# A change to a kernel

A Trainium2 kernel in raw Bass. Each change is traced through the code before it is run; then its result is given, and at the end why.

## The inputs

From the reference program:

~~~python
D_MODEL = 1024
BATCH = 1
SEQ = 1024
DEPTH = 1
DEC_BATCH = 8
DEC_SEQ = 1
PAST_LEN = 2048
PAGE_SIZE = 128
RW_HEADS = 8
RW_HEAD = 64
RW_WIDTH = RW_HEADS * RW_HEAD
DECAY_LORA = 64
AAA_LORA = 64
GATE_LORA = 128
RW_COLS = 3 * RW_WIDTH + DECAY_LORA + AAA_LORA + GATE_LORA
RW_GN_EPS = 1e-5 * RW_HEAD * RW_HEAD
DA_HEADS = 4
DA_QK = 64
DA_V = 2 * DA_QK
DA_QK_WIDTH = 2 * DA_HEADS * DA_QK
DA_V_WIDTH = DA_HEADS * DA_V
DA_COLS = 2 * DA_QK_WIDTH + DA_V_WIDTH
GATE_COLS = 2 * D_MODEL
IN_COLS = RW_COLS + DA_COLS + GATE_COLS
D_FF = 128 * ((8 * D_MODEL // 3 + 127) // 128)
ROPE_THETA = 10000.0
Q_BLOCK = 128
NORM_EPS = 1e-6
F32 = jnp.float32
kernel_name = "rwkv7_diffattn_macaron_hybrid_step"
~~~

The reference program's inputs, by name, type and shape:

~~~text
x_prompt: float32 [1, 1024, 1024]
x_sample: float32 [8, 1, 1024]
cache_k: float32 [1, 160, 128, 8, 64]
cache_v: float32 [1, 160, 128, 4, 128]
state_wkv: float32 [1, 8, 8, 64, 64]
state_shift: float32 [1, 8, 1792]
page_table: int32 [8, 16]
ffn1_norm: float32 [1, 1024]
ffn1_up: float32 [1, 1024, 5632]
ffn1_down: float32 [1, 2816, 1024]
mix_norm: float32 [1, 1024]
w_in: float32 [1, 1024, 5376]
gate_bias: float32 [1, 2048]
rw_mu: float32 [1, 1792]
rw_w0: float32 [1, 512]
rw_w2: float32 [1, 64, 512]
rw_a0: float32 [1, 512]
rw_a2: float32 [1, 64, 512]
rw_g2: float32 [1, 128, 512]
rw_k_k: float32 [1, 512]
rw_k_a: float32 [1, 512]
rw_r_k: float32 [1, 8, 64]
rw_ln_w: float32 [1, 512]
rw_ln_b: float32 [1, 512]
da_lq1: float32 [1, 64]
da_lk1: float32 [1, 64]
da_lq2: float32 [1, 64]
da_lk2: float32 [1, 64]
da_subln: float32 [1, 512]
w_proj_a: float32 [1, 512, 1024]
w_proj_b: float32 [1, 512, 1024]
w_out: float32 [1, 1024, 1024]
ffn2_norm: float32 [1, 1024]
ffn2_up: float32 [1, 1024, 5632]
ffn2_down: float32 [1, 2816, 1024]
final_norm: float32 [1024]
~~~

## The kernel

This version passes the check below. Parts that the changes do not touch are left out, as marked.

~~~python
import concourse.bass as bass
from concourse import mybir
from concourse.alu_op_type import AluOpType as ALU
from contextlib import ExitStack
import math
import numpy as np
F32 = mybir.dt.float32
F32R = mybir.dt.float32r
I32 = mybir.dt.int32
ACT = mybir.ActivationFunctionType
AX = mybir.AxisListType.X
ds = bass.ds
P = 128
D = 1024
KT = D // P
NP = 1024
NS = 8
NT = NP + NS
NCH = 3
CH = NT // NCH
# ... lines 21 to 25 left out
HP = 4
QT0, VT0, GT0 = ZT, ZT + 2 * HP, ZT + 3 * HP
GT = 2 * KT
C = 128
# ... lines 30 to 45 left out
for _name, _n in PARAMS:
    ROW[_name] = NROWS
    NROWS += _n
ROW["lambda"] = NROWS
NROWS += 2
CONST_COLS = [("ident", 128), ("ones", 128), ("block_ones", 128), ("top_ones", 128), ("bottom_ones", 128),
              ("causal", 128), ("ident_stack", 64), ("strict_neg", 128), ("strict", 128), ("incl", 128),
              ("pair_ts_neg", 128), ("pair_st", 128)] + [(f"level{l}", 128) for l in range(LEVELS)]
LOOP_CONSTS = "strict_neg"
CONST_AT = {}
NCONST = 0
for _name, _n in CONST_COLS:
    CONST_AT[_name] = NCONST
    NCONST += _n
def shape_constants():
    table = np.zeros((P, NCONST), np.float32)
    r = np.arange(P)
    def put(name, a):
        table[:, CONST_AT[name]:CONST_AT[name] + a.shape[1]] = a
    put("ident", np.eye(P))
    put("ones", np.ones((P, P)))
    put("block_ones", (r[:, None] // 64 == r[None, :] // 64) * 1.0)
    put("top_ones", (r[:, None] < 64) * np.ones((P, P)))
    put("bottom_ones", (r[:, None] >= 64) * np.ones((P, P)))
    put("causal", np.where(r[None, :] <= r[:, None], 0.0, -1e30))
    put("ident_stack", (r[:, None] % 64 == np.arange(64)[None, :]) * 1.0)
    s, t = r[:, None], r[None, :]
    put("strict_neg", (s < t) * -1.0)
    put("strict", (s < t) * 1.0)
    put("incl", (s <= t) * 1.0)
    put("pair_ts_neg", ((s // 2 == t // 2) & (s > t)) * -1.0)
    put("pair_st", ((s // 2 == t // 2) & (s < t)) * 1.0)
    for l in range(LEVELS):
        half = 2 << l
        put(f"level{l}", ((s // (2 * half) == t // (2 * half)) & (s // half % 2 == 0) & (t // half % 2 == 1)) * 1.0)
    pos = np.concatenate([np.arange(NP), np.full(NS, PAGES * PAGE)]).astype(np.float32)
    inv = (np.float32(10000.0) ** (-np.arange(32, dtype=np.float32) / np.float32(32))).astype(np.float32)
    ang = (pos[None, :] * inv[r % 32][:, None]).astype(np.float32)
    sign = np.where(r % 64 < 32, 1.0, -1.0).astype(np.float32)[:, None]
    rot = np.stack([np.cos(ang), np.sin(ang) * sign], 1).astype(np.float32)
    fresh = np.broadcast_to((np.arange(NP) % C != MID).astype(np.float32), (P, NP)).copy()
    return table, rot, fresh
# ... lines 88 to 94 stand in the diff
                 for h, u in enumerate(PREP_AT) for part in range(4) for j in range(1 if part == 2 else 3)])
NSIDE = len(SIDE)
SIDE_AT = {}
for _i, _piece in enumerate(SIDE):
    SIDE_AT[_piece[2:]] = _i + 1
LINES = [
    [("x_loaded0", 16), ("k_back", 16)], [("x_loaded1", 16), ("q_back", 16)], [("x_loaded2", 16), ("cum_back0", 16)],
    [("x_loaded3", 16), ("cum_back1", 16)], [("x_loaded4", 16), ("state_loaded", 16 * NS)],
    [("x_loaded5", 16), ("g2_loaded", 16)], [("x_loaded6", 16), ("gd_back", 16)], [("x_loaded7", 16), ("lora_loaded", 32)],
    [("x_saved", 16 * KT), ("gate_saved0", 8 * GT)], [("params_loaded2", 16 * len(PARAMS)), ("gate_saved1", 8 * GT)],
# ... lines 105 to 112 stand in the diff
    [("x_squared", 9), ("lam_exp", 1), ("z_act", 2), ("s_exp", 2), ("osum_moved", NS), ("ck_r_moved0", NC), ("yb_high", HP)],
    [("rstd_moved", 3), ("kk_scaled", HP), ("o_sq", HP), ("ck_u_moved0", NC), ("merge_high", KT)],
    [("kk_sq", HP), ("ck_y_out", NC), ("y_moved1", 4)], [("o_root", 1)],
    [("tok_clear", 1), ("par_moved", 2), ("lam_prod", 1), ("x_scaled", 9), ("rope_done", 8), ("z_place", ZT), ("neg_max", 32),
     ("ck_lt", 16), ("row_diag", 5 * HP), ("yb_full", HP), ("merge_full", KT), ("y_moved0", 5)],
    [("x_low", 9), ("vsam_made", HP), ("z_last", ZT), ("w_ready", 32), ("ck_l_read", 16), ("state_new", HP), ("yb_split", HP),
     ("merged", KT)],
    [("ksam_made", 1), ("s_self_prod", 1), ("s_max_part", 1), ("s_shifted", 2), ("s_sum_part", 1),
     ("s_weights", 2), ("o_sample", NS), ("o_mean", 1), ("ck_x", 16), ("wkv_made", 1), ("y_centred", HP)],
    [("q_diag", NS), ("w_hi_moved", 16), ("ck_ak", 16), ("y_var", HP)],
    [("wsam_made", HP), ("ck_arb", 16), ("bonus_prod", HP)], [("run_made", HP), ("ck_x_level", 80), ("y_final", HP)],
    [("kk_made", HP), ("ck_y_level", 96), ("ya_split", HP), ("merge_a_free", KT)], [("z_mixed", ZT), ("ck_r_moved1", NC)],
    [("norm_inverse", HP), ("ck_u_moved1", NC)],
    [("x_trans", 18), ("kv_trans", 16), ("scores_done", 32), ("ck_gram", 24), ("rows_made", HP), ("o_spread", HP), ("y_trans", 9)],
    [("par_trans", 1), ("rstd_rows", 2), ("lam_sums", 1), ("s_sum", 1),
     ("o_sums", 1), ("wkv_trans", 1), ("y_sum", HP), ("tok_summed", 1)],
    [("side_made", NSIDE), ("w_trans_lo", 32), ("ck_tok", 24), ("y_sq_sum", HP)],
    [("w_trans_hi", 16), ("ck_t1", 96), ("bonus_sum", HP)],
    [("o_done", 32), ("ck_d", 96), ("g_made", HP), ("merge_a", KT)],
    [("value_used", 32), ("ck_r", 16)], [("osum_trans", NS), ("ck_u", 16)],
    [("z_diff", ZT), ("ck_mask", 96)], [("b_made", HP), ("ck_at", NC)], [("kp_made", HP), ("ck_bt", NC)],
    [("s_max_all", 1), ("ck_kt", NC)],
]
PRIMED = {
    "vector": ["w_split0", "w_split1", "psum_free0", "psum_free1"],
    "tensor": ["unit_done0", "unit_done1"],
}
class Events(dict):
    def __init__(self, nc, ctx):
        super().__init__()
        self.nc, self.ctx, self.base = nc, ctx, {}
        for line in LINES:
            shared, total = self.make(line[0][0]), 0
            for name, n in line:
                self[name], self.base[name] = shared, total
                total += n
        for names in PRIMED.values():
            self.base.update((name, 1) for name in names)
    def prime(self, eng, engine):
        for name in PRIMED[engine]:
            eng.sem_inc(self[name], 1)
    def make(self, name):
# ... lines 155 to 158 left out
    def at(self, name, n):
        return self[name], n + self.base.get(name, 0)
def build(nc, A):
    ctx = ExitStack()
    with ctx:
        ev = Events(nc, ctx)
# ... lines 165 to 167 left out
        def at(name, cols, offset=None, dt=F32):
            if offset is None:
                offset = place[0]
                place[0] = (place[0] + cols * 4 + 31) // 32 * 32
            return nc.alloc_sbuf_tensor_at(name, [P, cols], dt, offset=offset)
        stg = [at(f"w_stage{s}", KT * P)[:, :].rearrange("p (k n) -> p k n", n=P) for s in range(2)]
        whi = [at(f"w_hi{s}", KT * P, dt=F32R)[:, :].rearrange("p (k n) -> p k n", n=P) for s in range(2)]
        wlo = [at(f"w_lo{s}", KT * P, dt=F32R)[:, :].rearrange("p (k n) -> p k n", n=P) for s in range(2)]
# ... lines 176 to 212 left out
        X = tiles("x_res", 0, KT)
# ... lines 214 to 267 left out
        LTs, btm, Xs, Ys, T1s, arbs = [per_head(C, 2) for _ in range(6)]
        akx = [work(HP * 2 * C).rearrange("p (h a t) -> p h a t", h=HP, a=2) for _ in range(2)]
        ar = [work(HP * 2 * C).rearrange("p (h a t) -> p h a t", h=HP, a=2) for _ in range(2)]
        bts, kts = [per_head(C, 2) for _ in range(2)]
        vtok, ktok, btok = per_head(C, 3)
        Pinv, = per_head(C, 1)
        Pb, = per_head(C + 1, 1)
        Rs, Us = [work(2 * HP * 64).rearrange("p (x h j) -> p x h j", x=2, h=HP) for _ in range(2)]
# ... lines 276 to 289 left out
        x_save = nc.dram_tensor("x_save", (KT, P, NT), F32).ap()
        g_save = nc.dram_tensor("gate_save", (GT, P, NT), F32).ap()
        q_save, k_save, r_save, v_save, kk_save, b_save, kp_save, cum_save = [
            nc.dram_tensor(name + "_save", (HP, P, NT), F32).ap()
# ... lines 294 to 298 left out
        def ch3(a):
            return a.rearrange("p (c n) -> p c n", c=NCH)
# ... lines 301 to 320 left out
        def side_of(n):
            return [(i,) + piece[1:] for i, piece in enumerate(SIDE) if piece[0] == n]
# ... lines 323 to 337 left out
        def loop(eng, n, body, end=False):
            if n - end > 0:
                with eng.Fori(0, n - end) as i:
# ... lines 341 to 349 left out
        halves = (slice(0, 64), slice(64, 128))
# ... lines 351 to 367 left out
        R_PS, U_PS = [[ps4(b + x) for x in range(2)] for b in (6, 2)]
        DS_PS = ps4(4)
        Y_PS = [ps4(5, 0, C), ps4(0, 0, C)]
# ... lines 371 to 374 left out
        def _(sp):
# ... lines 376 to 385 left out
            def ffn_loads(first, up, down, done=0):
                for j0, n in GROUPS:
                    with sp.Fori(0 if j0 else done, n) as i:
# ... lines 389 to 391 left out
                    with sp.Fori(0, KT // 2) as i:
# ... lines 393 to 395 left out
            def w_loads(first, name, tile, n):
                with sp.Fori(0, n // 2) as i:
# ... lines 398 to 408 left out
            sp.wait_ge(*ev.at("pages_loaded", 16))
# ... lines 410 to 442 left out
            sp.wait_ge(*ev.at("state_stored", 16 * NS))
            with sp.Fori(0, KT // 2) as i:
# ... lines 445 to 456 left out
        def _(pool):
            for name, n in PARAMS[HP:]:
                pool.dma_start(prow[ROW[name]:ROW[name] + n, :], rows(name)).then_inc(ev["params_loaded2"], 16)
            for i, name in enumerate(("da_lq1", "da_lq2", "da_lk1", "da_lk2")):
# ... lines 461 to 463 left out
            pool.dma_start(ptab[:, :], A["page_table"].rearrange("(a b) n -> a (b n)", a=1))\
                .then_inc(ev["pages_loaded"], 16)
            for k in range(KT):
                pool.wait_ge(*ev.at(f"psum_free{k % 2}", LAST1 + k // 2 + 1))
                pool.dma_start(x_save[k], X[:, k, :]).then_inc(ev["x_saved"], 16)
# ... lines 469 to 497 left out
            for n in range(UNITS):
# ... lines 499 to 509 left out
                for h in range(HP):
                    if PREP_AT[h] + 4 == n:
# ... lines 512 to 522 left out
                if n == 16:
                    pool.wait_ge(*ev.at("side_moved", SIDE_AT["z_rows", 0, 0]))
                    pool.dma_start(A["shift_prompt"][0].rearrange("b (m p) -> (b m) p", p=P), zrow[0:ZT, :])\
                        .then_inc(ev["z_rows_stored"], 16)
                    pool.dma_start(A["shift_sample"][0].rearrange("b (m p) -> (b m) p", p=P), zrow[ZT:9 * ZT, :])\
                        .then_inc(ev["z_rows_stored"], 16)
            pool.wait_ge(*ev.at("s_max_part", 1))
            nc.gpsimd.partition_all_reduce(smax, smaxp, P, bass.bass_isa.ReduceOp.max).then_inc(ev["s_max_all"], 1)
            pool.dma_start(masks, A["const_table"][:, CONST_AT[LOOP_CONSTS]:NCONST]).then_inc(ev["masks_loaded"], 16)
# ... lines 532 to 535 left out
            pool.wait_ge(*ev.at("z_stored1", 16 * ring_before(ZT + 1)))
            pool.wait_ge(*ev.at("z_rows_stored", 32))
            for dst, src, done in ((KKn, kk_save, "kk_back"), (Bf, b_save, "b_back"), (Kf, kp_save, "kp_back"),
                                   (Rf, r_save, "r_back"), (Vf, v_save, "v_back")):
                for h in range(HP):
                    pool.dma_start(dst[:, h, :], src[h]).then_inc(ev[done], 16)
            def products(c):
                now = slice(c * C, (c + 1) * C)
                pool.wait_ge(*ev.at("ck_p", 2 * c + 2))
                if c >= 2:
                    pool.wait_ge(*ev.at("ck_y", c - 1))
                nc.gpsimd.tensor_tensor(ar[c % 2][:, :, 0, :], KKn[:, :, now], Pb[:, :, 0:C], ALU.mult).then_inc(ev["ck_at"], 1)
                nc.gpsimd.tensor_tensor(bts[c % 2], Bf[:, :, now], Pinv, ALU.mult).then_inc(ev["ck_bt"], 1)
                nc.gpsimd.tensor_tensor(kts[c % 2], Kf[:, :, now], Pinv, ALU.mult).then_inc(ev["ck_kt"], 1)
                nc.gpsimd.tensor_tensor(ar[c % 2][:, :, 1, :], Rf[:, :, now], Pb[:, :, 1:C + 1], ALU.mult).then_inc(ev["ck_rt"], 1)
            for done in ("kk_back", "b_back", "kp_back", "r_back"):
                pool.wait_ge(*ev.at(done, 16 * HP))
            pool.wait_ge(*ev.at("masks_loaded", 16))
            pool.wait_ge(*ev.at("o_sums", 1))
            products(0)
            for c in range(NC):
                for l in range(LEVELS):
                    for x in range(2):
                        if l == 0:
                            pool.wait_ge(*ev.at("ck_lt", 2 * c + x + 1))
                        else:
                            pool.wait_ge(*ev.at("ck_t1", level(c, l - 1, x)))
                        nc.gpsimd.tensor_tensor(btm[x], LTs[x], over_heads(K(f"level{l}")), ALU.mult).then_inc(ev["ck_mask"], 1)
                    if l == 0:
                        for x in range(2):
                            nc.gpsimd.tensor_tensor(Ys[x], LTs[x], over_heads(K("pair_st")), ALU.mult).then_inc(ev["ck_y_pair"], 1)
                        for x in range(2):
                            pool.wait_ge(*ev.at("ck_y_pair", 2 * c + x + 1))
                            nc.gpsimd.tensor_tensor(Ys[x], Ys[x], over_heads(K("ident")), ALU.add).then_inc(ev["ck_y_first"], 1)
                    if l == 2 and c + 1 < NC:
                        products(c + 1)
            pool.wait_ge(*ev.at("wkv_made", 1))
            pool.dma_start(A["wkv_prompt"][0, 0].rearrange("(h two) i j -> i h two j", two=2),
                           wfin[0:64].rearrange("i h (two j) -> i h two j", two=2)).then_inc(ev["wkv_stored"], 16)
            pool.wait_ge(*ev.at("state_new", HP))
            for b in range(NS):
                pool.dma_start(A["wkv_sample"][0, b].rearrange("(h two) i j -> (two i) h j", two=2), St[:, :, b, :])\
                    .then_inc(ev["state_stored"], 16)
# ... lines 579 to 594 stand in the diff
        @block.scalar
        def _(act):
            sc = nc.scalar
            def split(s, c):
                act.wait_ge(*ev.at(f"w_loaded{s}", (c + 1) * 32))
                act.wait_ge(*ev.at(f"unit_done{s}", c))
                sc.activation(whi[s], stg[s], ACT.Copy).then_inc(ev[f"w_high{s}"], 1)
            for name, n in PARAMS[0:HP]:
                act.dma_start(prow[ROW[name]:ROW[name] + n, :], rows(name)).then_inc(ev["params_loaded"], 16)
            act.dma_start(srow[0:NS * ZT, :], A["state_shift"][0].rearrange("b (m p) -> (b m) p", p=P))\
                .then_inc(ev["params_loaded"], 16)
            for t in range(10):
                n = P if t < 8 else NS
                if t < 9:
                    for half in range(2):
                        act.wait_ge(*ev.at("x_trans", 2 * t + half + 1))
                        sc.activation(X[:, 4 * half:4 * half + 4, t * P:t * P + n],
                                      PS[:, 6 + half, 0:4 * n].rearrange("p (k n) -> p k n", k=4), ACT.Copy)\
                            .then_inc(ev[f"x_moved{half}"], 1)
                if t:
                    b = slice((t - 1) * P, (t - 1) * P + (P if t < 9 else NS))
                    act.wait_ge(*ev.at("x_scaled", t))
                    sc.activation(H[0][:, :, b], turned(t - 1), ACT.Copy).then_inc(ev["x_high"], 1)
                if t < 9:
                    if t >= 2:
                        act.wait_ge(*ev.at("x_squared", t - 1))
                    else:
                        act.wait_ge(*ev.at("tok_clear", 1))
                    sc.activation(xsq[t % 2][0:n, :], xin[0:n, t, :], ACT.Square, accum_out=tok[0:n, t:t + 1])\
                        .then_inc(ev["x_squared"], 1)
                if t in (2, 3):
                    split(t - 2, 0)
            act.wait_ge(*ev.at("tok_mean", 1))
            sc.activation(tok, tok, ACT.Sqrt).then_inc(ev["tok_root"], 1)
            act.wait_ge(*ev.at("rstd_rows", 1))
            for half in range(2):
                sc.activation(rstd[:, 512 * half:512 * half + 512], PS[:, 6 + half, :], ACT.Copy).then_inc(ev["rstd_moved"], 1)
            act.wait_ge(*ev.at("rstd_rows", 2))
            sc.activation(rstd[:, NP:NT], PS[:, 6, 0:NS], ACT.Copy).then_inc(ev["rstd_moved"], 1)
            def x_final(m, k, c):
                name, acc = NORMS[m]
                act.wait_ge(*ev.at(f"psum_free{k % 2}", c + 1))
                if m < 2:
                    sc.activation(H[0][:, k, :], X[:, k, :], ACT.Copy, scale=param(name, k)).then_inc(ev["h_high"], 1)
                if k >= 3:
                    act.wait_ge(*ev.at("sq_added", m * (KT - 1) + k - 2))
                sc.activation(T[:, k % 2, :] if k else acc, X[:, k, :], ACT.Square).then_inc(ev["sq_made"], 1)
                if m == 2:
                    sc.activation(X[:, k, :], X[:, k, :], ACT.Copy, scale=param(name, k)).then_inc(ev["y_scaled"], 1)
# ... lines 644 to 647 left out
            def ffn(first, pairs, m):
                for gi, (j0, n) in enumerate(GROUPS):
# ... lines 650 to 663 left out
                    with act.Fori(1 if gi == 0 else 0, n) as i:
# ... lines 665 to 752 left out
            for n in range(UNITS):
# ... lines 754 to 764 left out
                for h in range(HP):
                    if PREP_AT[h] == n:
                        squares(h)
                    if PREP_AT[h] + 4 == n:
# ... lines 769 to 771 left out
                for h in range(HP):
                    if PREP_AT[h] + 1 == n:
# ... lines 774 to 830 left out
            for c in range(NC):
                move(c, 0, vtok)
# ... lines 833 to 843 left out
                sc.activation(Rs[:, 0], R_PS[0], ACT.Copy).then_inc(ev["ck_r_moved0"], 1)
                act.wait_ge(*ev.at("ck_u", 2 * c + 1))
                sc.activation(Us[:, 0], U_PS[0], ACT.Copy, scale=-1.0).then_inc(ev["ck_u_moved0"], 1)
                act.wait_ge(*ev.at("ck_y", c + 1))
                for x in range(2):
                    last = sc.activation(CUM[halves[x], :, c * C:(c + 1) * C], Y_PS[x][halves[x]], ACT.Copy)
# ... lines 850 to 857 left out
            act.wait_ge(*ev.at("wkv_stored", 16))
# ... lines 859 to 883 left out
        def _(dve):
# ... lines 885 to 888 left out
            def split(s, c):
                dve.wait_ge(*ev.at(f"w_high{s}", c + 1))
                in_turn(v.tensor_tensor(wlo[s], stg[s], whi[s].bitcast(F32), ALU.subtract).then_inc(ev[f"w_split{s}"], 1))
# ... lines 892 to 903 left out
            for t in range(10):
                n = P if t < 8 else NS
                if t < 9:
                    dve.wait_ge(*ev.at("x_moved1", t + 1))
                    in_turn(v.tensor_tensor(turned(t), X[:, :, t * P:t * P + n],
# ... lines 909 to 921 left out
            def x_final(m, k):
                name, acc = NORMS[m]
                if m < 2:
                    dve.wait_ge(*ev.at("h_high", m * KT + k + 1))
                    in_turn(v.scalar_tensor_tensor(H[1][:, k, :], X[:, k, :], param(name, k), H[0][:, k, :].bitcast(F32),
# ... lines 927 to 936 left out
            def ffn(first, pairs, m):
                for gi, (j0, n) in enumerate(GROUPS):
# ... lines 939 to 956 left out
                    with dve.Fori(1 if gi == 0 else 0, n) as i:
# ... lines 958 to 960 left out
                    def down(i, m=None):
                        for s in range(2):
# ... lines 963 to 966 left out
                            xm = flat(X[:, ds(k, 1), :])
# ... lines 968 to 971 left out
                    if gi < len(GROUPS) - 1:
                        with dve.Fori(0, KT // 2) as i:
# ... lines 974 to 987 left out
            for u in range(3 * HP):
                s, h = u % 2, u % HP
                split((u + 1) % 2, AT_QK + (u + 1) // 2)
                if u == 0:
# ... lines 992 to 995 left out
                    dve.wait_ge(*ev.at("x_saved", 16 * KT))
# ... lines 997 to 1058 left out
            for n in range(UNITS):
# ... lines 1060 to 1088 left out
                for h in range(HP):
                    if PREP_AT[h] == n:
                        decay_sums(h)
                    if PREP_AT[h] + 1 == n:
                        inverse_norms(h)
                    if PREP_AT[h] + 3 == n:
# ... lines 1095 to 1169 left out
            dve.wait_ge(*ev.at("masks_loaded", 16))
            eye = over_heads(K("ident"))
            both = K("strict", 2 * C).rearrange("p (a t) -> p a t", a=2).unsqueeze(1).broadcast_to([P, HP, 2, C])
            for c in range(NC):
# ... lines 1174 to 1180 left out
                for x in range(2):
                    in_turn(v.tensor_tensor(akx[x], AK_PS[x].rearrange("p h (a t) -> p h a t", a=2), both, ALU.mult)
                            .then_inc(ev["ck_ak"], 1))
                dve.wait_ge(*ev.at("ck_gram", 3 * c + 3))
                for x in range(2):
                    in_turn(v.tensor_tensor(arbs[x], ABR_PS[x], over_heads(K("incl")), ALU.mult).then_inc(ev["ck_arb"], 1))
# ... lines 1187 to 1193 left out
                in_turn(v.tensor_copy(Rs[:, 1], R_PS[1]).then_inc(ev["ck_r_moved1"], 1))
                dve.wait_ge(*ev.at("ck_u", 2 * c + 2))
                in_turn(v.tensor_scalar(Us[:, 1], U_PS[1], -1.0, None, ALU.mult).then_inc(ev["ck_u_moved1"], 1))
# ... lines 1197 to 1207 left out
            for h in range(HP):
                for n, vec in enumerate((KKn[:, h, NP:NT], wsam[:, h, :], Bf[:, h, NP:NT], Kf[:, h, NP:NT], Rf[:, h, NP:NT])):
# ... lines 1210 to 1227 left out
                dve.wait_ge(*ev.at("ya_high", h))
                in_turn(v.scalar_tensor_tensor(ch3(t0), dense[0], -1.0 / 64, ch3(y), ALU.mult, ALU.add).then_inc(ev["y_centred"], 1))
                dve.wait_ge(*ev.at("y_sq_sum", h + 1))
                in_turn(v.tensor_scalar(ch3(rstd), dense[1], 1.0 / 64, GN_EPS, ALU.mult, ALU.add).then_inc(ev["y_var"], 1))
                in_turn(v.scalar_tensor_tensor(t1, Rf[:, h, :], param("rw_r_k", h), Kf[:, h, :], ALU.mult, ALU.mult)\
                    .then_inc(ev["bonus_prod"], 1))
                dve.wait_ge(*ev.at("y_root", h + 1))
                in_turn(v.reciprocal(rstd, rstd))
                in_turn(v.scalar_tensor_tensor(t0, t0, param("rw_ln_w", h), rstd, ALU.mult, ALU.mult))
                dve.wait_ge(*ev.at("bonus_sum", h + 1))
                in_turn(v.tensor_tensor(ch3(t1), ch3(Vf[:, h, :]), dense[0], ALU.mult))
                in_turn(v.scalar_tensor_tensor(t0, t0, param("rw_ln_b", h), t1, ALU.add, ALU.add))
                dve.wait_ge(*ev.at("g_made", h + 1))
                in_turn(v.tensor_tensor(ch3(t0), ch3(t0), dense[1], ALU.mult).then_inc(ev["y_final"], 1))
                dve.wait_ge(*ev.at("ya_high", h + 1))
                in_turn(v.tensor_tensor(YA[1][:, h, :], t0, YA[0][:, h, :].bitcast(F32), ALU.subtract).then_inc(ev["ya_split"], 1))
                in_turn(v.tensor_copy(small[:, 62:63], param("lambda", 0)))
                in_turn(v.tensor_copy(small[:, 63:64], param("lambda", 0)))
            for h in range(HP + 1):
                if h < HP:
                    dve.wait_ge(*ev.at("o_spread", h + 1))
                    in_turn(v.scalar_tensor_tensor(ch3(T[:, h % 2, :]), ch3(Q[:, h, :]), param("da_subln", h), dense[h % 2],
                                                   ALU.mult, ALU.mult).then_inc(ev["yb_full"], 1))
                if h:
                    dve.wait_ge(*ev.at("yb_high", h))
                    in_turn(v.tensor_tensor(YB[1][:, h - 1, :], T[:, (h - 1) % 2, :], YB[0][:, h - 1, :].bitcast(F32), ALU.subtract)\
                        .then_inc(ev["yb_split"], 1))
            split(0, AT_MERGE)
            def merge(i, end):
                for s in range(2):
                    split(1 - s, i + (AT_MERGE + s))
                    dve.wait_ge(*ev.at(f"gates_back{s}", i * 32 + 32))
                    m = i * 2 + s
                    ga, gb = gring[:, s, 0, :], gring[:, s, 1, :]
                    dve.wait_ge(*ev.at("merge_high", m))
                    dve.wait_ge(*ev.at("merge_a", m + 1))
                    in_turn(v.tensor_tensor(ch3(T[:, 0, :]), ch3(ga), dense[0], ALU.mult).then_inc(ev["merge_a_free"], 1))
                    dve.wait_ge(*ev.at(f"unit_done{s}", i + (AT_MERGE + 1)))
                    in_turn(v.tensor_tensor(ch3(T[:, 1, :]), ch3(gb), dense[1], ALU.mult).then_inc(ev[f"psum_free{s}"], 1))
                    dve.wait_ge(*ev.at(f"psum_free{s}", i + (AT_MERGE + 1)))
                    in_turn(v.tensor_tensor(T[:, 0, :], T[:, 0, :], T[:, 1, :], ALU.add).then_inc(ev["merge_full"], 1))
                    dve.wait_ge(*ev.at("merge_high", m + 1))
# ... lines 1270 to 1279 stand in the diff
            ffn(AT_FFN2, FT, 2)
            dve.wait_ge(*ev.at("tok_summed", 1))
            in_turn(v.tensor_scalar(tok[:, 0:8], PS[:, 6, 0:8], 1.0 / D, EPS, ALU.mult, ALU.add).then_inc(ev["tok_mean"], 1))
            in_turn(v.tensor_scalar(tok[0:NS, 8:9], PS[0:NS, 6, 8:9], 1.0 / D, EPS, ALU.mult, ALU.add)\
                .then_inc(ev["tok_mean"], 1))
            dve.wait_ge(*ev.at("tok_root", 2))
            in_turn(v.reciprocal(tok, tok).then_inc(ev["tok_done"], 1))
            dve.wait_ge(*ev.at("tok_done", 2))
            for t in range(0, 9, 2):
                n = P if t < 8 else NS
                dve.wait_ge(*ev.at("y_trans", t + 1))
                if t >= 4:
                    dve.wait_ge(*ev.at(f"y_stored{t % 4}", 16 * (t // 4)))
                b = 1024 * (t % 3)
                in_turn(v.tensor_scalar(yout[t % 4][0:n, :], PSf[0:n, b:b + 1024], tok[0:n, t:t + 1], None, ALU.mult)\
                    .then_inc(ev["y_moved0"], 1))
        @block.tensor
        def _(pe):
            ev.prime(pe, "tensor")
            mm = nc.tensor.matmul
            def product(s, R, nk, k0=0, w0=0, norm=None, pairs=None, sides=(), ready=None):
                for k in range(nk):
                    for piece in sides:
                        if piece[1] == k:
                            side_piece(*piece)
                    if ready is not None:
                        pe.wait_ge(*ev.at(ready, k + 1))
                    if norm is not None:
                        pe.wait_ge(*ev.at("h_ready", norm * KT + k + 1))
                        if k == 5:
# ... lines 1310 to 1317 stand in the diff
            def unit(s, c, R, nk=KT, norm=None, pairs=None, sides=(), ready=None):
                pe.wait_ge(*ev.at(f"w_split{s}", c + 1))
                pe.wait_ge(*ev.at(f"psum_free{s}", c))
                product(s, R, nk, 0, s, norm, pairs, sides, ready).then_inc(ev[f"unit_done{s}"], 1)
            def norm_sum(m):
                pe.wait_ge(*ev.at("sq_added", (m + 1) * (KT - 1)))
                pe.wait_ge(*ev.at("psum_free1", (AT_QK, AT_FFN2)[m]))
                column_sums(1, K("ones"), NORMS[m][1]).then_inc(ev["sq_summed"], 1)
            def first_units(c, m):
                unit(0, c, H, norm=m)
                pe.wait_ge(*ev.at("mean_made", m + 1))
                unit(1, c, H)
            def column_sums(s, what, src):
                for j in range(NCH):
                    last = mm(dense[s][:, j], what, src[:, j * CH:(j + 1) * CH], start=True, stop=True)
                return last
            def turn_x(t):
                n = P if t < 8 else NS
                pe.wait_ge(*ev.at(f"x_loaded{t}", 16))
                for half in range(2):
                    if t:
                        pe.wait_ge(*ev.at(f"x_moved{half}", t))
                    for k in range(4):
                        at = (4 * half + k) * P
                        last = nc.tensor.transpose(PS[:, 6 + half, k * n:(k + 1) * n], xin[0:n, t, at:at + P],
                                                   K("ident")[0:n, 0:n])
                    last.then_inc(ev["x_trans"], 1)
            def third(s, j):
                for k in range(KT):
                    for n, (w, r) in enumerate(((whi, H[0]), (whi, H[1]), (wlo, H[0]))):
                        last = mm(dense[s][:, j], w[s][:, k, :], r[:, k, j * CH:(j + 1) * CH],
                                  start=(k == 0 and n == 0), stop=(k == KT - 1 and n == 2))
                return last
            pe.wait_ge(*ev.at("ident_loaded", 16))
            turn_x(0)
            turn_x(1)
            pe.wait_ge(*ev.at("params_loaded", 16 * (HP + 1)))
            pe.wait_ge(*ev.at("params_loaded2", 16 * len(PARAMS)))
            nc.tensor.transpose(PS[:, 5, 0:NROWS], prow[0:NROWS, :], K("ident")[0:NROWS, 0:NROWS])
            nc.tensor.transpose(PS[:, 5, P:P + NS * ZT], srow[0:NS * ZT, :], K("ident")[0:NS * ZT, 0:NS * ZT])\
                .then_inc(ev["par_trans"], 1)
            for t in range(2, 6):
                turn_x(t)
# ... lines 1361 to 1376 left out
            for t in range(8):
                last = mm(PS[:, 6 + t // 4, (t % 4) * P:(t % 4 + 1) * P], tok[:, t:t + 1].broadcast_to([P, P]), K("ident"),
# ... lines 1379 to 1382 left out
            mm(PS[:, 6, 0:NS], tok[:, 8:9].broadcast_to([P, P]), K("ident")[:, 0:NS], start=True, stop=True)\
                .then_inc(ev["rstd_rows"], 1)
            def ffn(first, pairs):
                for gi, (j0, n) in enumerate(GROUPS):
                    if gi == 0 and first:
                        first_units(first, 1)
                    with pe.Fori(1 if gi == 0 else 0, n) as i:
# ... lines 1390 to 1395 left out
                    with pe.Fori(1, KT // 2) as i:
# ... lines 1397 to 1400 left out
            def units(first, n, R):
                def body(i, end):
                    for s in range(2):
                        unit(s, i + first, R)
# ... lines 1405 to 1418 left out
            for u in range(3 * HP):
# ... lines 1420 to 1423 left out
                if u == 2:
                    pe.wait_ge(*ev.at("lam_prod", 1))
                    mm(PS[:, 7, 0:1], K("top_ones"), small[:, 2:3], start=True, stop=True)
                    mm(PS[:, 7, 1:2], K("bottom_ones"), small[:, 2:3], start=True, stop=True).then_inc(ev["lam_sums"], 1)
# ... lines 1428 to 1432 left out
            def side_piece(i, k, kind, a, j):
# ... lines 1434 to 1442 left out
                if kind == "q":
                    pe.wait_ge(*ev.at("q_diag", a + 1))
                    last = mm(out, K("ones"), Qdg, start=True, stop=True)
                if kind == "self":
                    pe.wait_ge(*ev.at("s_self_prod", 1))
                    mm(out[:, 0:32], K("top_ones"), qk_cols, start=True, stop=True)
                    last = mm(out[:, 32:64], K("bottom_ones"), qk_cols, start=True, stop=True)
# ... lines 1450 to 1452 left out
                if kind in ("w", "a"):
# ... lines 1454 to 1456 left out
                    q = halves[kind == "a"]
                    last = mm(out[:, 0:CH], lw2[q, a * P:(a + 1) * P], zwa[q, third], start=True, stop=True)
                if kind == "kk":
                    pe.wait_ge(*ev.at("kk_sq", a + 1))
                    for t in range(9):
                        b = token_tile(t)
                        last = mm(out[0:b.stop - b.start, 2 * t:2 * t + 2], fac[:, b], heads, start=True, stop=True)
                if kind == "back":
                    pe.wait_ge(*ev.at("norm_inverse", a + 1))
                    for t in range(3 * j, 3 * j + 3):
                        b = token_tile(t)
                        n = b.stop - b.start
                        for x, q in enumerate(halves):
                            last = mm(out[q, (t - 3 * j) * P:(t - 3 * j) * P + n],
# ... lines 1471 to 1482 left out
            def sample_sums():
                pe.wait_ge(*ev.at("s_sum_part", 1))
                pe.wait_ge(*ev.at("k_used1", 4 * NS // 2))
                mm(PS[:, 7, 0:64], K("ones"), smaxp, start=True, stop=True).then_inc(ev["s_sum"], 1)
            def weight_values(f):
# ... lines 1488 to 1493 left out
                for j in range(4):
                    g = 4 * (f % 4) + j
                    last = mm(PS[0:HP, 7, :], VIEW_W[:, b, g, :], vring[:, f % 2, j, :], start=(g == 0), stop=(g == PAGES - 1))
                last.then_inc(ev["value_used"], 1)
            def turn_sums(b):
                pe.wait_ge(*ev.at("osum_moved", b + 1))
                for h in range(HP):
                    last = mm(PS[:, 7, h:h + 1], osum[0:HP, h * P:(h + 1) * P], K("ident")[0:HP, h:h + 1], start=True, stop=True)
                last.then_inc(ev["osum_trans"], 1)
            def scores(step):
# ... lines 1504 to 1506 left out
                for m in range(2):
                    q = halves[m]
                    for j in range(0, n, 512):
                        w = min(512, n - j)
                        last = mm(PSf[:, m * 1024 + j:m * 1024 + j + w], Q[q, h, qi * P:n], Kr[q, h, j:j + w],
# ... lines 1512 to 1514 left out
            for step in range(8 * HP):
# ... lines 1516 to 1536 left out
                for t in range(qi + 1):
                    last = mm(PS[:, 6, 0:P], Vtok[:, t, h * P:(h + 1) * P], wT[s][:, t * P:(t + 1) * P],
# ... lines 1539 to 1548 left out
            for h in range(HP):
                pe.wait_ge(*ev.at("o_sq", h + 1))
                for j in range(NCH):
                    last = mm(dense[0][0:HP, j], osel[:, HP * h:HP * h + HP], osq[:, h, j * CH:(j + 1) * CH],
# ... lines 1553 to 1556 left out
            for c in range(NC):
                art, bt, kt = ar[c % 2], bts[c % 2], kts[c % 2]
# ... lines 1559 to 1563 left out
                for h in range(HP):
                    for x, q in enumerate(halves):
                        mm(L_PS[x][:, h], art[q, h, 0, :], bt[q, h, :], start=True, stop=True)
                for h in range(HP):
                    for x, q in enumerate(halves):
                        last = mm(ABA_PS[x][:, h], bt[q, h, :], art[q, h, 0, :], start=True, stop=True)
# ... lines 1570 to 1572 left out
                pe.wait_ge(*ev.at("ck_s", c + 1))
                for h in range(HP):
                    for x, q in enumerate(halves):
                        last = mm(AK_PS[x][:, h], kt[q, h, :], art[q, h].rearrange("p a t -> p (a t)"), start=True, stop=True)
                last.then_inc(ev["ck_gram"], 1)
                pe.wait_ge(*ev.at("ck_l_read", 2 * c + 2))
                for h in range(HP):
                    for x, q in enumerate(halves):
                        last = mm(ABR_PS[x][:, h], bt[q, h, :], art[q, h, 1, :], start=True, stop=True)
                last.then_inc(ev["ck_gram"], 1)
                def turn(k, src):
                    for h in range(HP):
                        last = nc.tensor.transpose(TOK_PS[k][:, h], src[:, h], K("ident"))
                    last.then_inc(ev["ck_tok"], 1)
                pe.wait_ge(*ev.at("ck_ak", 2 * c + 2))
                turn(0, Vf[:, :, now])
                for l in range(LEVELS):
                    for x in range(2):
                        pe.wait_ge(*ev.at("ck_mask", level(c, l, x)))
                        if l == 0:
                            pe.wait_ge(*ev.at("ck_x", 2 * c + x + 1))
                        else:
                            pe.wait_ge(*ev.at("ck_x_level", c * (2 * LEVELS - 2) + 2 * (l - 1) + x + 1))
                        for h in range(HP):
                            last = mm(T1_PS[x][:, h], btm[x][:, h], Xs[x][:, h], start=True, stop=True)
                        last.then_inc(ev["ck_t1"], 1)
                    if l == 0:
                        turn(1, kt)
                    if l == 1:
                        pe.wait_ge(*ev.at("ck_tok_moved", 3 * c + 1))
                        turn(2, bt)
                    for x in range(2):
                        pe.wait_ge(*ev.at("ck_t1_moved", level(c, l, x)))
                        if l == 0:
                            pe.wait_ge(*ev.at("ck_y_first", 2 * c + x + 1))
                            pe.wait_ge(*ev.at("ck_arb", 2 * c + x + 1))
                        else:
                            pe.wait_ge(*ev.at("ck_y_level", level(c, l - 1, x)))
                        if l < LEVELS - 1:
                            for h in range(HP):
                                mm(DX_PS[x][:, h], Ys[x][:, h], T1s[x][:, h], start=True, stop=True)
                        for h in range(HP):
                            last = mm(DY_PS[x][:, h], T1s[x][:, h], Ys[x][:, h], start=True, stop=True)
# ... lines 1616 to 1625 stand in the diff
                    pe.wait_ge(*ev.at(f"ck_r_moved{x}", c + 1))
                    for h in range(HP):
                        last = mm(U_PS[x][:, h], Ys[x][:, h], Rs[:, x, h, :], start=True, stop=True)
                    last.then_inc(ev["ck_u"], 1)
                for x, q in enumerate(halves):
                    pe.wait_ge(*ev.at(f"ck_u_moved{x}", c + 1))
                    for h in range(HP):
# ... lines 1633 to 1643 stand in the diff
                last = nc.tensor.transpose(ps4(6, 0, P)[0:64, h], Ss[NC % 2][:, h], K("ident"))
            last.then_inc(ev["wkv_trans"], 1)
            pe.wait_ge(*ev.at("ck_y_out", NC))
            pe.wait_ge(*ev.at("wkv_made", 1))
            for h in range(HP):
                pe.wait_ge(*ev.at("row_diag", 5 * h + 5))
                if h:
                    pe.wait_ge(*ev.at("state_new", h))
                for n in range(5):
                    last = mm(PS[:, n, :], K("block_ones"), dg[:, n].rearrange("p b j -> p (b j)"), start=True, stop=True)
                last.then_inc(ev["rows_made"], 1)
            pe.wait_ge(*ev.at("state_new", HP))
            pe.wait_ge(*ev.at("g2_loaded", 16))
            pe.wait_ge(*ev.at("gd_back", 16))
            pe.wait_ge(*ev.at("ck_y_out", NC))
            for h in range(HP):
                pe.wait_ge(*ev.at("y_final", h))
                column_sums(0, K("block_ones"), CUM[:, h, :]).then_inc(ev["y_sum"], 1)
                pe.wait_ge(*ev.at("y_sq", h + 1))
                column_sums(1, K("block_ones"), T[:, 1, :]).then_inc(ev["y_sq_sum"], 1)
                pe.wait_ge(*ev.at("bonus_prod", h + 1))
                column_sums(0, K("block_ones"), T[:, 1, :]).then_inc(ev["bonus_sum"], 1)
                column_sums(1, G2[:, h * P:(h + 1) * P], gd).then_inc(ev["g_made"], 1)
            pe.wait_ge(*ev.at("y_final", HP))
            pe.wait_ge(*ev.at("o_rstd", 1))
            for h in range(HP):
                if h >= 2:
                    pe.wait_ge(*ev.at("yb_full", h - 1))
                for j in range(NCH):
                    last = mm(dense[h % 2][:, j], K("ident")[0:HP, h:h + 1].broadcast_to([HP, P]),
                              rmix[0:HP, j * CH:(j + 1) * CH], start=True, stop=True)
                last.then_inc(ev["o_spread"], 1)
            pe.wait_ge(*ev.at("ya_split", HP))
            def merge(i, head=False):
                for s in range(2):
                    m = i * 2 + s
                    pe.wait_ge(*ev.at(f"w_split{s}", i + (AT_MERGE + 1)))
                    if not (head and s == 0):
                        pe.wait_ge(*ev.at("merge_a_free", m))
                    product(0, YA, HP, 0, s).then_inc(ev["merge_a"], 1)
                    if head and s == 0:
                        pe.wait_ge(*ev.at("yb_split", HP))
# ... lines 1686 to 1688 left out
            with pe.Fori(1, KT // 2) as i:
# ... lines 1690 to 1695 left out
            for t in range(9):
                n = P if t < 8 else NS
                last = mm(PS[0:n, 6, t:t + 1], rstd[:, t * P:t * P + n], K("ones")[:, 0:1], start=True, stop=True)
            last.then_inc(ev["tok_summed"], 1)
            pe.wait_ge(*ev.at("y_scaled", KT))
            for t in range(9):
# ... lines 1702 to 1705 left out
                for k in range(KT):
                    last = nc.tensor.transpose(PSf[0:n, b + k * P:b + (k + 1) * P], X[:, k, t * P:t * P + n], K("ident"))
# ... lines 1708 to 1737 left out
~~~

## The check

Each version is built for the chip and then run in the instruction-level simulator with its race detector on. The run must end, and the outputs must be finite and agree with the reference within bounds. A version can fail by a data race, a semaphore race, a deadlock, NaN or inf, wrong values, a read of memory that it has not written, or a refusal by the build. The simulator fills memory that was never written with NaN and refuses most reads of bytes that still belong to an earlier tile.

## Change 1, to the kernel above

~~~diff
--- before.py
+++ after.py
@@ -88,7 +88,7 @@
 UNITS = ZT + GT
 GROUPS_OF = [0 if n == 0 else 2 if n in (15, 20, 26) else 1 for n in range(UNITS)]
 HALF_OF = [n for n in range(UNITS) for _ in range(GROUPS_OF[n])]
-PREP_AT = [5, 11, 17, 23]
+PREP_AT = [4, 10, 16, 22]
 SIDE = sorted([(1, 3, "rows", 0, 0), (1, 4, "rows", 1, 0), (2, 1, "self", 0, 0), (15, 3, "z_rows", 0, 0)]
               + [(HALF_OF[4 * b], 6, "q", b, 0) for b in range(NS)]
               + [(u + part, 1 + 3 * j, ("w", "a", "kk", "back")[part], h, j)
@@ -105,8 +105,8 @@
     [("rotary_loaded", 16), ("v_stored", 32)], [("q_saved", 16 * HP), ("kk_back", 16 * HP)],
     [("k_saved", 16 * HP), ("b_back", 16 * HP)], [("k_stored0", 16 * HP), ("kp_back", 16 * HP)],
     [("k_stored1", 16 * HP), ("r_back", 16 * HP)], [("row_stored", 32), ("v_back", 16 * HP)],
-    [("pages_loaded", 16), ("masks_loaded", 16)], [("z_rows_stored", 32), ("wkv_stored", 16)],
-    [("state_stored", 16 * NS), ("x_back", 16)],
+    [("pages_loaded", 16), ("masks_loaded", 16), ("x_back", 32)], [("z_rows_stored", 32), ("wkv_stored", 16)],
+    [("state_stored", 16 * NS)],
     [("x_moved0", 9), ("kv_moved0", 8), ("probs_made", 64), ("ck_t1_moved", 96), ("y_sq", HP)],
     [("x_moved1", 9), ("kv_moved1", 8), ("w_lo_moved", 32), ("ck_p", 16), ("y_root", HP)],
     [("x_high", 9), ("side_moved", NSIDE), ("o_moved", 32), ("ck_tok_moved", 24), ("ya_high", HP)],
@@ -579,16 +579,21 @@
             pool.wait_ge(*ev.at("ya_split", HP))
             pool.wait_ge(*ev.at("gate_saved0", 16 * (GT // 2)))
             pool.wait_ge(*ev.at("gate_saved1", 16 * (GT // 2)))
-            with pool.Fori(0, KT // 2) as i:
+            def gate_pair(i):
                 for s in range(2):
                     pool.wait_ge(*ev.at(f"psum_free{s}", i + AT_MERGE))
                     for a in range(2):
                         pool.dma_start(gring[:, s, a, :],
                                        g_save[ds(i * 2 + (s + a * KT), 1)].rearrange("a p n -> (a p) n"))\
                             .then_inc(ev[f"gates_back{s}"], 16)
+            gate_pair(0)
+            pool.wait_ge(*ev.at("x_saved", 16 * KT))
+            pool.wait_ge(*ev.at("yb_split", HP))
+            pool.dma_start(X[:, 0:4, :], x_save[0:4].rearrange("k p n -> p k n")).then_inc(ev["x_back"], 16)
+            with pool.Fori(1, KT // 2) as i:
+                gate_pair(i)
             pool.wait_ge(*ev.at("merged", KT))
-            pool.wait_ge(*ev.at("x_saved", 16 * KT))
-            pool.dma_start(X, x_save.rearrange("k p n -> p k n")).then_inc(ev["x_back"], 16)
+            pool.dma_start(X[:, 4:8, :], x_save[4:8].rearrange("k p n -> p k n")).then_inc(ev["x_back"], 16)
             for name, n in (("v_stored", 2), ("k_stored0", HP), ("k_stored1", HP), ("row_stored", 2),
                             ("z_rows_stored", 2), ("wkv_stored", 1), ("state_stored", NS)):
                 pool.wait_ge(*ev.at(name, 16 * n))
@@ -1270,10 +1275,11 @@
                     in_turn(v.tensor_tensor(flat(M[1][:, ds(m, 1), :]), T[:, 0, :], flat(M[0][:, ds(m, 1), :]).bitcast(F32),
                                     ALU.subtract).then_inc(ev["merged"], 1))
             loop(dve, KT // 2, merge, False)
-            dve.wait_ge(*ev.at("x_back", 16))
             for k in range(KT):
                 s = k % 2
                 split(1 - s, AT_OUT + (k + 1) // 2)
+                if k % 4 == 0:
+                    dve.wait_ge(*ev.at("x_back", 16 * (k // 4 + 1)))
                 dve.wait_ge(*ev.at(f"unit_done{s}", AT_OUT + k // 2 + 1))
                 in_turn(v.tensor_tensor(ch3(X[:, k, :]), ch3(X[:, k, :]), dense[s], ALU.add).then_inc(ev[f"psum_free{s}"], 1))
                 x_final(1, k)
@@ -1310,8 +1316,8 @@
                             norm_sum(norm)
                     if pairs is not None and k in (0, nk - 1):
                         pe.wait_ge(*ev.at("ff_low", pairs if k else pairs - 1))
-                    for n, (w, r) in enumerate(((whi, R[0]), (whi, R[1]), (wlo, R[0]))):
-                        for j in range(NCH):
+                    for j in range(NCH):
+                        for n, (w, r) in enumerate(((whi, R[0]), (whi, R[1]), (wlo, R[0]))):
                             last = mm(dense[s][:, j], w[w0][:, k0 + k, :], r[:, k, j * CH:(j + 1) * CH],
                                       start=(k == 0 and n == 0), stop=(k == nk - 1 and n == 2))
                 return last
@@ -1616,10 +1622,12 @@
                         last.then_inc(ev["ck_d"], 1)
                 old = Ss[c % 2]
                 pe.wait_ge(*ev.at("ck_tok_moved", 3 * c + 3))
-                for x, q in enumerate(halves):
+                for h in range(HP):
+                    for x, q in enumerate(halves):
+                        mm(R_PS[x][:, h], art[q, h, 0, :], old[q, h, :], start=(h == 0), stop=False)
+                for x in range(2):
                     for h in range(HP):
-                        mm(R_PS[x][:, h], art[q, h, 0, :], old[q, h, :], start=True, stop=False)
-                        last = mm(R_PS[x][:, h], akx[x][:, h, 0, :], vtok[:, h, x * 64:(x + 1) * 64], start=False, stop=True)
+                        last = mm(R_PS[x][:, h], akx[x][:, h, 0, :], vtok[:, h, x * 64:(x + 1) * 64], start=False, stop=(h == HP - 1))
                     last.then_inc(ev["ck_r"], 1)
                 for x in range(2):
                     pe.wait_ge(*ev.at("ck_y_level", level(c, LEVELS - 1, x)))
@@ -1633,11 +1641,15 @@
                         mm(DS_PS[q, h], ktok[:, h, q], vtok[:, h, q], start=True, stop=False)
                         last = mm(DS_PS[q, h], btok[:, h, q], Us[:, x, h, :], start=False, stop=True)
                 last.then_inc(ev["ck_ds"], 1)
-                for x, q in enumerate(halves):
-                    for h in range(HP):
-                        mm(Y_PS[x][q, h], old[q, h, :], art[q, h, 1, :], start=True, stop=False)
+                for h in range(HP):
+                    for x, q in enumerate(halves):
+                        mm(Y_PS[x][q, h], old[q, h, :], art[q, h, 1, :], start=(h == 0), stop=False)
+                for h in range(HP):
+                    for x, q in enumerate(halves):
                         mm(Y_PS[x][q, h], vtok[:, h, q], akx[x][:, h, 1, :], start=False, stop=False)
-                        last = mm(Y_PS[x][q, h], Us[:, x, h, :], arbs[x][:, h], start=False, stop=True)
+                for h in range(HP):
+                    for x, q in enumerate(halves):
+                        last = mm(Y_PS[x][q, h], Us[:, x, h, :], arbs[x][:, h], start=False, stop=(h == HP - 1))
                 last.then_inc(ev["ck_y"], 1)
             pe.wait_ge(*ev.at("ck_s", NC + 1))
             for h in range(HP):
~~~

### Trace

1. The hunks in order.
- `PREP_AT` moves one unit earlier, from [5, 11, 17, 23] to [4, 10, 16, 22]. It touches the positions in `SIDE`, the `SIDE_AT` numbers and the `PREP_AT[h] + d == n` tests on pool, act and dve.
- `LINES`: `x_back` leaves the `state_stored` semaphore and joins `pages_loaded`/`masks_loaded` with total 32.
- Pool: `gate_pair(0)` is peeled and the `X` reload is split. `X[:, 0:4]` goes after `x_saved` and `yb_split`, `X[:, 4:8]` after `merged`.
- DVE: the `x_back` wait becomes 16 at k = 0 and 32 at k = 4.
- `product`: the j and n loops swap, on `dense[s][:, j]`.
- `R_PS[x]` (banks 6, 7): matmuls reordered, `start=(h == 0)`.
- `Y_PS[x]` (banks 5, 0): three passes, x innermost, `start=(h == 0)`.

2. Semaphore values. The bases on the shared line are `pages_loaded` 0, `masks_loaded` 16, `x_back` 32, so the new DVE waits are for 48 and 64. Pool issues `masks` long after `ptab`, and passes `masks_loaded` (32) before `products(0)`. The count therefore stands at 32 before either `X` DMA. `state_stored` keeps base 0 and its waits stay at 128.

3. Can the wait for 48 be met by different increments? DMA A is `X[:, 0:4, :]`, DMA B is `X[:, 4:8, :]`; both carry `.then_inc(ev["x_back"], 16)`. The pool lines between them are the `Fori` of `gate_pair(i)`, with waits on `psum_free{s}` at `i + AT_MERGE`, and `pool.wait_ge(*ev.at("merged", KT))`. No pool line waits on `x_back`.

4. Is B ordered after A's completion through another engine? `psum_free{s}` and `merged` come from DVE's `merge`. Its waits are `w_high`, `gates_back{s}`, `merge_high`, `merge_a`, `unit_done{s}` and `psum_free{s}`. The only printed `x_back` waits follow `loop(dve, KT // 2, merge, False)`, that is after DVE has raised `merged` to 8. Pool can then issue B while DVE reaches `dve.wait_ge(*ev.at("x_back", 16 * (k // 4 + 1)))` at k = 0, and nothing places B behind that wait.

5. Does the queue order A before the later gate loads that DVE waits for? Trips i = 1..3 issue gate DMAs after A on the same pool queue, and DVE waits for `gates_back{s}` at 64, 96 and 128. The Trainium skill, "DMA: Bandwidth & Descriptors", states that DMAs on one queue are not ordered for the author except through the completion semaphore. It also warns that two DMAs in flight on one semaphore let the later one's engine increments fill the earlier one's count. It adds that an engine's semaphore write lands after that engine's earlier writes, so on silicon A's data has very likely landed once a later 16-engine gate DMA completes. That is a property of the engines, not a wait in the program: A's increment of `x_back` is observed by nobody before B is issued. By the printed waits, 48 can be 32 + A, 32 + B, or a mix. This is a semaphore race, and behind it the read `ch3(X[:, 0, :])` is not tied to A.

6. The wait for 64 at k = 4 needs all 32 increments, so k = 4..7 read both halves complete.

7. Does the early write into `X[:, 0:4]` hit live data? Before the change the whole reload waited for `merged` at 8, which suggests that `X`'s bytes are reused during the mixer. `X = tiles("x_res", 0, KT)`, and the placement of `YA`, `YB`, `M`, `Q` and `gring` is in lines left out. A is guarded by `ya_split` at 4, `x_saved` at 128 and `yb_split` at 4. `yb_split` at 4 follows DVE's last read of `Q[:, h, :]` in `yb_full`, which fits `Q` lying under `X[:, 0:4]`; the printed lines cannot confirm or refute it. PE's merge still reads `YA` and `YB` at that time, and their addresses are not printed.

8. Deadlock from the peel? Pool waits for `psum_free{s}` at `0 + AT_MERGE`, as trip 0 did before, then for `yb_split` at 4. DVE raises `yb_split` before `split(0, AT_MERGE)` and needs only `o_spread` and `yb_high`, neither from pool's later lines. `gate_pair(0)` with a Python 0 gives `ds(s + a * 8, 1)`, rows 0, 8, 1, 9 of `g_save`; trip 3 gives 6, 14, 7, 15, within 16. Each `gates_back{s}` still gains 32 per trip. No cycle arises.

9. `product` with j outside n. At k = 0 the order is j0: n0 (start), n1, n2, then j1 likewise. CH = 1032 / 3 = 344 fp32 columns, more than half a bank, so each `dense[s][:, j]` needs its own bank. Each bank sees one `start` first and 3·nk − 1 accumulations. `last` is still k = nk − 1, j = 2, n = 2, and matmuls complete in program order, so `unit_done` and `merge_a` cover the unit.

10. `R_PS` bits. `ps4(b + x)` gives bank 6 for x = 0 and bank 7 for x = 1, four heads of 64 columns. The Trainium skill, "PSUM — Partial Sum Buffer", allows one `first_mm` per bank and quadrant when later groups use disjoint columns. h = 0 writes 128 partitions with `start` and clears the bank's bits; h = 1..3 find them clear and overwrite; the `akx` pass adds. The sums are right for every c.

11. Row tiles. The first pass alternates row tile 0 (bank 6) and row tile 64 (bank 7), which are different banks. The same page forbids different row tiles in one bank at once; the following full-array `akx` matmul into bank 6 comes after the row-64 matmul into bank 7 and conflicts with its rows, so it does not overlap as a separate tile. Bank 7 is now written a few matmuls earlier, behind the same `ck_tok_moved` wait at 3c + 3, with no wait removed between the x trips.

12. `Y_PS`. x = 0 writes bank 5 partitions 0–63, x = 1 bank 0 partitions 64–127, 4 × 128 = 512 columns. `start` at h = 0 clears that bank's two quadrants, later heads overwrite, passes two and three add. `Us[:, x]` is covered by the `ck_u_moved{x}` waits in the `DS_PS` loop above. `last` is h = 3, x = 1, the final matmul, and `ck_y` gains 1 per chunk.

13. `PREP_AT`. For h = 0 the pieces fall in units 4 ("w"), 5 ("a"), 6 ("kk"), 7 ("back") at k = 1, 4, 7. The "q" pieces sit at k = 6 and "z_rows" at (15, 3), so no (unit, k) pair collides; `NSIDE` is unchanged and `SIDE_AT` is recomputed. Whether unit 4's inputs exist by then, and the waits that guard them, lie in lines left out.

14. Weighing. The printed fault is in steps 3 to 5: B is issued on `x_back` with nothing ordering it after A's completion or after DVE's wait for 48. The missing order holds on every schedule, although by timing A would finish first and the values would be right. The overlap question of step 7 and the shift of step 13 would be met earlier but rest on unprinted lines. The run is expected to be stopped by a semaphore race on `x_back`, with a pass possible if the detector treats the pool queue as ordered.

Verdict before the run: it fails with a semaphore race (chance of passing: 30 in 100).

### Result

The version passed the check. It also gave the right result on a Trainium2 chip.

## Why change 1 passed

A near version failed with a semaphore race:

~~~text
SemaphoreRace: Pool (I-5026) increments semaphore 118:s_state_stored from 128 to 144 and is not ordered after SP (I-4171)'s wait for it >= 128, which can be met by Pool (I-5007) (incremented it to 16), Pool (I-5008) (incremented it to 32), Pool (I-5009) (incremented it to 48), Pool (I-5010) (incremented it to 64), Pool (I-5011) (incremented it to 80), Pool (I-5012) (incremented it to 96), Pool (I-5013) (incremented it to 112), Pool (I-5014) (incremented it to 128) and also by Pool (I-5008) (incremented it to 32), Pool (I-5009) (incremented it to 48), Pool (I-5010) (incremented it to 64), Pool (I-5011) (incremented it to 80), Pool (I-5012) (incremented it to 96), Pool (I-5013) (incremented it [cut]
~~~

From that version to this one:

~~~diff
--- before.py
+++ after.py
@@ -106,6 +106,6 @@
     [("k_saved", 16 * HP), ("b_back", 16 * HP)], [("k_stored0", 16 * HP), ("kp_back", 16 * HP)],
     [("k_stored1", 16 * HP), ("r_back", 16 * HP)], [("row_stored", 32), ("v_back", 16 * HP)],
-    [("pages_loaded", 16), ("masks_loaded", 16)], [("z_rows_stored", 32), ("wkv_stored", 16)],
-    [("state_stored", 16 * NS), ("x_back", 32)],
+    [("pages_loaded", 16), ("masks_loaded", 16), ("x_back", 32)], [("z_rows_stored", 32), ("wkv_stored", 16)],
+    [("state_stored", 16 * NS)],
     [("x_moved0", 9), ("kv_moved0", 8), ("probs_made", 64), ("ck_t1_moved", 96), ("y_sq", HP)],
     [("x_moved1", 9), ("kv_moved1", 8), ("w_lo_moved", 32), ("ck_p", 16), ("y_root", HP)],
~~~

The weakest place is the early reload `X[:, 0:4, :]`, whose 16 now arrives long before `merged`. In the near version `x_back` shared the `state_stored` semaphore, so it raised 128 to 144 (I-5026), ordered neither after `sp.wait_ge(*ev.at("state_stored", 16 * NS))` nor after the increments that this wait counts. By the message's rule, that wait could then be met by a set other than the eight state stores. The original kernel had the same sharing, but its single reload stood behind `merged` at 8, which likely follows SP's wait through the merge weights (lines left out).

Hunk 1 moves `x_back` behind `masks_loaded`. Pool itself passes 32 there, and DVE's wait for 32 precedes `yb_split`, which pool awaits before the reload.

DVE's wait for 48 also holds. The second reload follows `merged` at 8, which follows DVE's waits on `gates_back{s}` up to 128, counting gate DMAs that pool issued after the first reload. The Trainium skill, "DMA: Bandwidth & Descriptors", states that each engine's semaphore write lands only after that engine's earlier writes, and that pool-issued DMAs post from all 16 engines. The first reload's 16 is therefore complete before the second is issued. No message shows whether the detector follows this order. The chip result was right in the reported run.

The trace in hindsight. Step 5 went wrong: "By the printed waits, 48 can be 32 + A, 32 + B, or a mix." It had already cited the strongly ordered semaphore write, then dismissed it as "a property of the engines, not a wait in the program". It assumed that only a wait on `x_back` itself can place A's increment before B. The printed chain does it on the chip, through that strongly ordered write: A, then `gate_pair(i)` for i = 1..3 on the same queue, `dve.wait_ge(*ev.at(f"gates_back{s}", i * 32 + 32))` up to 128, `merged` at 8, then B. The warning about two DMAs on one semaphore needs both in flight together.

Step 4's "nothing places B behind that wait" is true but harmless, since only A's increments exist until B is issued after them. Step 14's "missing order holds on every schedule" is false. Step 2 called the `state_stored` side unchanged without asking why `x_back` left it, which was the real risk. Step 13 is loose in one detail that changes nothing: "kk" has a single piece per head, at k = 1, not at k = 1, 4, 7.

To carry over. When a DMA increment on a shared semaphore moves earlier, check for every wait for a lower count on that semaphore, on every engine, that the increment is ordered after the wait or after the increments that the wait counts. Before calling a race between two pool DMAs on one semaphore, check whether the second follows a full wait on a pool DMA issued after the first, whose strongly ordered increments come from every engine that the first used.
